# Hybrid layer: pooling, gated linear attention, cross-attention and convolutional SwiGLU feed-forward

A Trainium2 kernel in Tile, and a series of changes to it. Each change is traced through the code, then its result is given.

The kernel runs one layer over 1024 tokens in two blocks of 512: pooling and gated linear attention, cross-attention to 256 memory tokens, then a convolutional SwiGLU feed-forward whose up-projection is mostly done by Strassen products. Each fp32 operand of `mm3` is split into a high and a low float32r part, and `mm3` adds three matmuls into one PSUM bank. Most matmul work sits in generators queued in `plan`; `weave` and `fill` interleave their steps with the vector, scalar and GpSimd chains by the costs that both sides yield. Projection weights come through `Stream` in job order, from a raw tile into `whi` and `wlo` tiles. Semaphores and slots follow from the order of the code, and the copies of `wunit` and the loads of `dma` and `bcast_row` traced while `starting` is non-empty are also kept in program order.

## The inputs

The reference program's inputs, by name, type and shape:

~~~text
x: float32 [1, 1024, 1024]
mem: float32 [1, 256, 1024]
norm_mix_w: float32 [1, 1024]
w_in: float32 [1, 1024, 2064]
pool_w: float32 [1, 4, 128, 128]
pool_scale: float32 [1, 512]
gk_w2: float32 [1, 16, 256]
gk_b: float32 [1, 256]
gla_norm_w: float32 [1, 128]
w_out: float32 [1, 1024, 1024]
norm_xattn_w: float32 [1, 1024]
norm_mem_w: float32 [1, 1024]
xattn_wq: float32 [1, 1024, 1024]
xattn_wkv: float32 [1, 1024, 2048]
xattn_wo: float32 [1, 1024, 1024]
norm_ffn_w: float32 [1, 1024]
ffn_w_up: float32 [1, 1024, 5632]
ffn_conv_w: float32 [1, 3, 5632]
ffn_conv_b: float32 [1, 5632]
ffn_w_down: float32 [1, 2816, 1024]
norm_final_w: float32 [1024]
~~~

## The kernel

This version passes the check below.

~~~python
from contextlib import ExitStack
import concourse.bass as bass
import concourse.tile as tile
from concourse import mybir
from concourse.masks import make_identity
from concourse._compat import with_exitstack
F32 = mybir.dt.float32
F32R = mybir.dt.float32r
AF = mybir.ActivationFunctionType
ALU = mybir.AluOpType
AX = mybir.AxisListType
PSUM = bass.MemoryType.PSUM
P = 128
T = 1024
D = 1024
KT = D // P
TB = 512
NB = T // TB
M = 256
DFF = 2816
NF = DFF // P
EPS = 1e-6
WINDOWS = (2, 4, 8, 16)
HALO = 16
OFF_Q, OFF_K, OFF_V, OFF_R = 512, 768, 1024, 1552
class Pair:
    def __init__(self, hi, lo):
        self.hi, self.lo = hi, lo
    def __getitem__(self, idx):
        return Pair(self.hi[idx], self.lo[idx])
@with_exitstack
def hybrid_layer(ctx: ExitStack, tc: tile.TileContext, x, mem, norm_mix_w, w_in, pool_w, pool_scale,
                 gk_w2, gk_b, gla_norm_w, w_out, norm_xattn_w, norm_mem_w, wq, wkv, wo,
                 norm_ffn_w, w_up, conv_w, conv_b, w_down, norm_final_w, out):
    nc = tc.nc
    const = ctx.enter_context(tc.tile_pool(name="const", bufs=1))
    big = ctx.enter_context(tc.tile_pool(name="big", bufs=40))
    wts = ctx.enter_context(tc.tile_pool(name="wts", bufs=4))
    tmp = ctx.enter_context(tc.tile_pool(name="tmp", bufs=6))
    small = ctx.enter_context(tc.tile_pool(name="small", bufs=8))
    first = ExitStack()
    mixc = first.enter_context(tc.tile_pool(name="mixc", bufs=1))
    psA = first.enter_context(tc.tile_pool(name="psA", bufs=5, space=PSUM))
    psB = first.enter_context(tc.tile_pool(name="psB", bufs=3, space=PSUM))
    uid = [0]
    psum_open = [True]
    def nm(s):
        uid[0] += 1
        return f"{s}{uid[0]}"
    def f4(*shape):
        return big.tile([P, *shape], F32, tag="big", name=nm("f"))
    def r4(*shape):
        return big.tile([P, *shape], F32R, tag="big", name=nm("r"))
    def t2(n=528):
        return tmp.tile([P, n], F32, tag="tmp", name=nm("t"))
    def sc(n):
        return small.tile([P, n], F32, tag="small", name=nm("s"))
    def bankA():
        return psA.tile([P, 512], F32, tag="psA", name=nm("pa"))
    def bankB():
        if not psum_open:
            return bankU()
        return psB.tile([P, 512], F32, tag="psB", name=nm("pb"))
    def mm3(ps, l, r, start, stop):
        nc.tensor.matmul(ps, l.hi, r.hi, start=start, stop=False)
        nc.tensor.matmul(ps, l.hi, r.lo, start=False, stop=False)
        nc.tensor.matmul(ps, l.lo, r.hi, start=False, stop=stop)
    def split(dst, src, scale=None):
        if scale is None:
            nc.scalar.activation(dst.hi, src, AF.Copy)
            nc.vector.tensor_tensor(dst.lo, src, dst.hi.bitcast(F32), ALU.subtract)
        else:
            nc.scalar.activation(dst.hi, src, AF.Copy, scale=scale)
            nc.vector.scalar_tensor_tensor(dst.lo, src, scale, dst.hi.bitcast(F32), ALU.mult, ALU.subtract)
    def cols(src, c0):
        return chunk((src[:, c0:c0 + P].rearrange("(k p) c -> p k c", p=P), KT, P))
    def rows(src, k0, nk, c0, n):
        return chunk((src[k0 * P:(k0 + nk) * P, c0:c0 + n].rearrange("(k p) c -> p k c", p=P), nk, n))
    def wunit(src, a, b):
        w = Pair(wts.tile([P, a, b], F32R, tag="whi", name=nm("wh")),
                 wts.tile([P, a, b], F32R, tag="wlo", name=nm("wl")))
        ia = nc.scalar.activation(w.hi, src, AF.Copy)
        ib = nc.vector.tensor_tensor(w.lo, src, w.hi.bitcast(F32), ALU.subtract)
        if starting:
            tc.keep_in_program_order(ia)
            tc.keep_in_program_order(ib)
        return w
    def chunk(spec):
        src, a, b, roomy = *spec, early[0]
        raw = []
        def issue():
            if not raw:
                raw.append(f4(a, b) if roomy else wts.tile([P, a, b], F32, tag="wraw", bufs=2, name=nm("wr")))
                dma(raw[0], src)
        if roomy:
            issues.append(issue)
        def unit(half):
            issue()
            return wunit(raw[0][:, half * (a // 2):(half + 1) * (a // 2), :], a // 2, b)
        return [lambda: unit(0), lambda: unit(1)]
    early, issues = [False], []
    class Stream:
        AHEAD = 2
        def __init__(self):
            self.make, self.units, self.pos = [], [], 0
        def load(self, upto):
            while len(self.units) < min(upto, len(self.make)):
                self.units.append(self.make[len(self.units)]())
        def take(self, ahead=AHEAD):
            self.load(self.pos + 1 + ahead)
            w, self.units[self.pos] = self.units[self.pos], None
            self.pos += 1
            return w
    ws = Stream()
    starting = [True]
    class Job:
        def __init__(self, specs, gen):
            self.specs, self.gen, self.done, self.open, self.limit = specs, gen, False, False, None
    plan = []
    def job(specs, gen):
        j = Job(specs, gen)
        for c in specs:
            ws.make.extend(c)
        plan.append(j)
        return j
    def step():
        if not plan or not plan[0].open:
            return None
        j = plan[0]
        if j.limit is not None:
            if j.limit == 0:
                return None
            j.limit -= 1
        if not hasattr(j.gen, "__next__"):
            j.gen = j.gen()
        for cost in j.gen:
            return cost
        j.done = True
        plan.pop(0)
        return 0.0
    def fill(us):
        while us > 0:
            c = step()
            if c is None:
                return
            us -= c
    def finish(j):
        while not j.done:
            plan[0].open, plan[0].limit = True, None
            step()
    def weave(chain):
        for us in chain:
            fill(us)
    def proj_feat(ps, h, n=TB):
        for k in range(KT):
            if k % 4 == 0:
                w = ws.take()
            mm3(ps, w[:, k % 4, :], h.k(k), k == 0, k == KT - 1)
            yield n * 3 / 2400
    def proj_tok(banks, feat, nk, step_k, n):
        for kc in range(0, nk, step_k // 2):
            w = ws.take()
            for i, ps in enumerate(banks):
                for kk in range(step_k // 2):
                    a = feat.k(kc + kk)
                    mm3(ps, a[:, i * P:(i + 1) * P], w[:, kk, :], kc + kk == 0, kc + kk == nk - 1)
                    yield n * 3 / 2400
    class Feat:
        def __init__(self, n, nk=KT):
            self.per = 1024 // n
            self.hi = [r4(self.per, n) for _ in range(nk // self.per)]
            self.lo = [r4(self.per, n) for _ in range(nk // self.per)]
        def k(self, k):
            return Pair(self.hi[k // self.per][:, k % self.per, :], self.lo[k // self.per][:, k % self.per, :])
        def put(self, k0, nk, c0, n, src, scale=None):
            for j in range(0, nk, self.per):
                m = min(self.per, nk)
                t, o = (k0 + j) // self.per, (k0 + j) % self.per
                split(Pair(self.hi[t][:, o:o + m, c0:c0 + n], self.lo[t][:, o:o + m, c0:c0 + n]),
                      src[:, j:j + m, :], scale)
    class Parts:
        def __init__(self):
            self.parts = []
        def k(self, k):
            return self.parts[k // 2].k(k % 2)
    ident = const.tile([P, P], F32, name="ident")
    make_identity(nc, ident)
    halfneg = const.tile([P, 4], F32, name="halfneg")
    nc.gpsimd.memset(halfneg, -0.5)
    def dma(dst, src):
        ins = nc.sync.dma_start(out=dst, in_=src)
        if starting:
            tc.keep_in_program_order(ins)
    def bcast_row(src, q=nc.gpsimd):
        w = f4(D)
        ins = q.dma_start(out=w, in_=src.partition_broadcast(P))
        if starting:
            tc.keep_in_program_order(ins)
        return w
    def load_x(t):
        xt = f4(D)
        dma(xt, x[t * P:(t + 1) * P, :])
        return xt
    def normed(xt, wb):
        y = f4(D)
        ss = sc(1)
        nc.scalar.activation(y, xt, AF.Square, accum_out=ss)
        nc.gpsimd.tensor_scalar(ss, ss, 1.0 / D, EPS, ALU.mult, ALU.add)
        rs = sc(1)
        nc.gpsimd.tensor_tensor(rs, ss, halfneg[:, 0:1], ALU.pow)
        nc.vector.scalar_tensor_tensor(y, xt, rs, wb, ALU.mult, ALU.mult)
        return y
    def put_T(xn, feat, c0):
        for q in range(2):
            ps = bankB()
            for j in range(4):
                nc.tensor.transpose(ps[:, j * P:(j + 1) * P], xn[:, (4 * q + j) * P:(4 * q + j + 1) * P], ident)
            feat.put(4 * q, 4, c0, P, ps.rearrange("p (k c) -> p k c", k=4))
    def norm_feat(tiles, wb, feat, lead=5.0):
        ahead = normed(tiles[0](), wb)
        yield lead
        for i in range(len(tiles)):
            xn = ahead
            if i + 1 < len(tiles):
                ahead = normed(tiles[i + 1](), wb)
            put_T(xn, feat, i * P)
            yield 4.0
    hmix = [None, None]
    vv, gl, kf, qf, rr, mixs = ([None, None] for _ in range(6))
    def vg_job(b):
        def gen():
            v = vv[b] = [f4(2, 512), f4(2, 512)]
            g = gl[b] = t2(64).rearrange("p (t c) -> p t c", t=4)
            for half in range(2):
                banks = [bankA() for _ in range(4)]
                yield from proj_tok([ps[:, 0:264] for ps in banks], hmix[b], KT, 4, 264)
                for i, ps in enumerate(banks):
                    vt = v[i // 2][:, i % 2, :]
                    if half == 0:
                        nc.scalar.activation(vt[:, 0:264], ps[:, 0:264], AF.Copy)
                    else:
                        nc.vector.tensor_copy(g[:, i, :], ps[:, 248:264])
                        nc.scalar.activation(vt[:, 264:512], ps[:, 0:248], AF.Copy)
        return job([rows(w_in, kc, 4, OFF_V + half * 264, 264) for half in range(2) for kc in (0, 4)], gen)
    def feat_job(src, c0, nf, h, evac, n=TB):
        def gen():
            for f in range(nf):
                ps = bankA()
                yield from proj_feat(ps[:, 0:n], h(), n)
                evac(f, ps[:, 0:n])
        return job([cols(src, c0 + f * P) for f in range(nf)], gen)
    def kq_job(b, off, dst):
        def evac(f, ps):
            if f == 0:
                dst[b] = f4(2, TB)
            nc.scalar.activation(dst[b][:, f, :], ps, AF.Copy)
        return feat_job(w_in, off, 2, lambda: hmix[b], evac)
    def r_job(b):
        def evac(f, ps):
            if f == 0:
                rr[b] = [f4(2, TB), f4(2, TB)]
            nc.scalar.activation(rr[b][f // 2][:, f % 2, :], ps, AF.Copy)
        return feat_job(w_in, OFF_R, 4, lambda: hmix[b], evac)
    def pool_mm(b, g, pooled):
        ps = bankB()
        nc.tensor.matmul(ps, poolw[:, g, :], pooled[:, 0:TB], start=True, stop=True)
        split(mixs[b].k(g), ps, pscale(g))
    def pool_job(b):
        def gen():
            pend = None
            for g, w in enumerate(WINDOWS):
                ps = bankA()
                yield from proj_feat(ps, hmix[b])
                pt = t2()
                nc.vector.tensor_copy(pt[:, 0:HALO], phalo[:, g, :])
                nc.scalar.activation(pt[:, HALO:], ps, AF.Copy)
                if b + 1 < NB:
                    nc.vector.tensor_copy(phalo[:, g, :], pt[:, TB:])
                s, o = pt, 0
                for j in range(g + 1):
                    d = 1 << j
                    o += d
                    s2 = t2()
                    nc.vector.tensor_tensor(s2[:, o:], s[:, o:], s[:, o - d:TB + HALO - d], ALU.add)
                    s = s2
                pooled = s2 = t2()
                nc.vector.scalar_tensor_tensor(pooled[:, 0:TB], s[:, HALO:], 1.0 / w, pt[:, HALO:], ALU.mult,
                                               ALU.subtract)
                if b == 0:
                    nc.vector.tensor_tensor(pooled[:, 0:w], s[:, HALO:HALO + w], invcnt[:, 0:w], ALU.mult)
                    nc.vector.tensor_tensor(pooled[:, 0:w], pooled[:, 0:w], pt[:, HALO:HALO + w], ALU.subtract)
                if pend:
                    pool_mm(*pend)
                    yield 0.9
                pend = (b, g, pooled)
            yield from spare(5.0)
            pool_mm(*pend)
        return job([cols(w_in, g * P) for g in range(4)], gen)
    def spare(us):
        return
        yield
    xres = [None] * 8
    def tok_job(src, feat, b, c0, n, reload=False, by_tile=False):
        sk = 1024 // n
        def gen():
            if by_tile:
                us = [ws.take(0) for _ in range(KT // (sk // 2))]
                for i in range(4):
                    ps = bankA()
                    for k in range(KT):
                        mm3(ps[:, 0:n], feat().k(k)[:, i * P:(i + 1) * P], us[k // (sk // 2)][:, k % (sk // 2), :],
                            k == 0, k == KT - 1)
                        yield n * 3 / 2400
                    xr = xres[4 * b + i][:, c0:c0 + n]
                    nc.vector.tensor_tensor(xr, ps[:, 0:n], xr, ALU.add)
                return
            banks = [bankA() for _ in range(4)]
            yield from proj_tok([ps[:, 0:n] for ps in banks], feat(), KT, sk, n)
            if reload:
                for i in range(4):
                    xres[4 * b + i] = load_x(4 * b + i)
            for i in range(4):
                xr = xres[4 * b + i][:, c0:c0 + n]
                nc.vector.tensor_tensor(xr, banks[i][:, 0:n], xr, ALU.add)
        return job([rows(src, kc, sk, c0, n) for kc in range(0, KT, sk)], gen)
    mem_t = Pair(None, None)
    att = {}
    def kmem_evac(f, ps):
        if f == 0:
            att["K"] = Feat(M)
        att["K"].put(f, 1, 0, M, ps.unsqueeze(1))
    def vmem_gen():
        V = att["V"] = [Pair(r4(D), r4(D)) for _ in range(2)]
        for half in range(2):
            banks = [bankA() for _ in range(2)]
            yield from proj_tok(banks, att["m"], KT, 2, 512)
            for i in range(2):
                split(V[i][:, half * 512:(half + 1) * 512], banks[i])
    hx, oo = [None, None], [None, None]
    def q_job(b, hd):
        def evac(f, ps):
            if f == 0:
                att["q", b, hd] = Feat(TB, 2)
            att["q", b, hd].put(f, 1, 0, TB, ps.unsqueeze(1), 0.0625)
        return feat_job(wq, hd * 256, 2, lambda: hx[b], evac)
    J = {}
    early[0] = True
    J["km"] = feat_job(wkv, 0, 8, lambda: att["m"], kmem_evac, M)
    J["vm"] = job([rows(wkv, kc, 2, D + half * 512, 512) for half in range(2) for kc in range(0, KT, 2)], vmem_gen)
    early[0] = False
    for b in range(NB):
        J["vg", b] = vg_job(b)
        J["k", b] = kq_job(b, OFF_K, kf)
        J["q", b] = kq_job(b, OFF_Q, qf)
        J["r", b] = r_job(b)
        J["p", b] = pool_job(b)
        for c0 in (0, 512):
            J["wout", b, c0] = tok_job(w_out, lambda b=b: mixs[b], b, c0, 512, c0 == 0)
    for hd in range(4):
        J["xq", 0, hd] = q_job(0, hd)
    for hd in range(4):
        J["xq", 1, hd] = q_job(1, hd)
        J["wo", 0, hd] = tok_job(wo, lambda: oo[0], 0, hd * 256, 256)
    J["wo", 1, 0] = tok_job(wo, lambda: oo[1], 1, 0, 512)
    J["wo", 1, 512] = tok_job(wo, lambda: oo[1], 1, 512, 256)
    J["wo", 1, 768] = tok_job(wo, lambda: oo[1], 1, 768, 256, by_tile=True)
    def allow(*keys):
        for k in keys:
            J[k].open = True
    def load_m(i):
        mt = f4(D)
        dma(mt, mem[i * P:(i + 1) * P, :])
        return mt
    mts = [load_m(0)]
    wb_mem = bcast_row(norm_mem_w, nc.sync)
    mts.append(load_m(1))
    att["m"] = Feat(M)
    xn = [normed(mts[i], wb_mem) for i in range(2)]
    ws.load(4)
    xts = [load_x(0)]
    wb_mix = bcast_row(norm_mix_w, nc.sync)
    for i in range(1, 4):
        issues[i + 1]()
        xts.append(load_x(i))
    put_T(xn[0], att["m"], 0)
    put_T(xn[1], att["m"], P)
    hmix[0] = Feat(TB)
    tm = mixc.tile([P, 130], F32, name="tm")
    nc.gpsimd.memset(tm, 0.0)
    nc.gpsimd.memset(tm[0:64, 0:64], -0.0625)
    nc.gpsimd.memset(tm[64:128, 64:128], 0.0625)
    nc.gpsimd.memset(tm[0:64, 128:129], 0.0625)
    nc.gpsimd.memset(tm[64:128, 129:130], 0.0625)
    nc.gpsimd.affine_select(out=tm[0:64, 0:64], in_=tm[0:64, 0:64], pattern=[[-1, 64]], compare_op=ALU.is_gt,
                            fill=0.0, base=0, channel_multiplier=1)
    nc.gpsimd.affine_select(out=tm[64:128, 64:128], in_=tm[64:128, 64:128], pattern=[[1, 64]],
                            compare_op=ALU.is_ge, fill=0.0, base=0, channel_multiplier=-1)
    invcnt = mixc.tile([P, 16], F32, name="invcnt")
    for t in range(16):
        nc.gpsimd.memset(invcnt[:, t:t + 1], 1.0 / (t + 1))
    glT = mixc.tile([17, TB], F32, name="glT")
    nc.gpsimd.memset(glT, 1.0)
    qbd = mixc.tile([P, 2, 2, P], F32, name="qbd")
    nc.gpsimd.memset(qbd, 0.0)
    state = mixc.tile([P, 2, P], F32, name="state")
    phalo = mixc.tile([P, 4, HALO], F32, name="phalo")
    nc.gpsimd.memset(phalo, 0.0)
    rows_a = f4(P)
    rows_b = f4(P)
    nc.sync.dma_start(out=rows_a[0:88, :], in_=conv_w[0:2, :].rearrange("w (f p) -> (w f) p", p=P))
    nc.sync.dma_start(out=rows_b[0:44, :], in_=conv_w[2, :].rearrange("(f p) -> f p", p=P))
    nc.sync.dma_start(out=rows_b[44:88, :], in_=conv_b.rearrange("(f p) -> f p", p=P))
    nc.sync.dma_start(out=rows_b[88:92, :], in_=pool_scale.rearrange("(f p) -> f p", p=P))
    nc.sync.dma_start(out=rows_b[92:93, :], in_=gla_norm_w.rearrange("(f p) -> f p", p=P))
    gkw = mixc.tile([17, 256], F32, name="gkw")
    nc.sync.dma_start(out=gkw[0:16, :], in_=gk_w2)
    nc.sync.dma_start(out=gkw[16:17, :], in_=gk_b.rearrange("(o c) -> o c", o=1))
    poolw = mixc.tile([P, 4, P], F32, name="poolw")
    nc.sync.dma_start(out=poolw, in_=pool_w.rearrange("g c d -> c g d"))
    vec = const.tile([P, 181], F32, name="vec")
    def make_vec():
        ps = bankB()
        nc.tensor.transpose(ps[:, 0:88], rows_a[0:88, :], ident[0:88, 0:88])
        nc.tensor.transpose(ps[:, 88:181], rows_b[0:93, :], ident[0:93, 0:93])
        nc.vector.tensor_copy(vec, ps[:, 0:181])
    def cw(j, f):
        return vec[:, j * 44 + f:j * 44 + f + 1]
    def cb(f):
        return vec[:, 132 + f:133 + f]
    def pscale(g):
        return vec[:, 176 + g:177 + g]
    gnw = vec[:, 180:181]
    def gla(b):
        lg = f4(4, 256)
        ps = bankB()
        for i in range(4):
            nc.tensor.transpose(ps[0:16, i * P:(i + 1) * P], gl[b][:, i, :], ident)
        nc.vector.tensor_copy(glT[0:16, :], ps[0:16, :])
        yield 1.5
        zs = []
        for j in range(2):
            ps = bankB()
            for i in range(2):
                c = 2 * j + i
                nc.tensor.matmul(ps[:, i * 256:(i + 1) * 256], glT[:, c * P:(c + 1) * P], gkw, start=True, stop=True)
            a = t2(512)
            nc.scalar.activation(a, ps, AF.Abs)
            zs.append((ps, a))
        for ps, a in zs:
            nc.scalar.activation(a, a, AF.Exp, scale=-1.0)
        for ps, a in zs:
            nc.scalar.activation(a, a, AF.Ln, bias=1.0)
        for j, (ps, a) in enumerate(zs):
            nc.vector.scalar_tensor_tensor(lg[:, 2 * j:2 * j + 2, :].rearrange("p t c -> p (t c)"), ps, 0.0, a,
                                           ALU.min, ALU.subtract)
        yield 8.0
        v, k, q = vv[b], kf[b], qf[b]
        pend = None
        for c in range(4):
            first = b == 0 and c == 0
            cs = slice(c * P, (c + 1) * P)
            vc = v[c // 2][:, c % 2, :]
            ps = bankB()
            gm = ps[:, 0:260].rearrange("p (h i) -> p h i", h=2)
            for hp in range(2):
                nc.tensor.matmul(gm[:, hp, :], lg[:, c, hp * P:(hp + 1) * P], tm, start=True, stop=True)
            e1 = t2(260).rearrange("p (h i) -> p h i", h=2)
            nc.scalar.activation(e1, gm, AF.Exp)
            kk = t2(512)
            ks = kk[:, 0:256].rearrange("p (h i) -> p h i", h=2)
            kt = kk[:, 256:512]
            nc.scalar.activation(ks, gm[:, :, 0:P], AF.Exp, scale=-1.0)
            qs = qbd
            for hh in range(2):
                ps_ = slice(64 * hh, 64 * hh + 64)
                nc.vector.scalar_tensor_tensor(qs[ps_, :, hh, :], q[ps_, :, cs], 0.125, e1[ps_, :, 0:P],
                                               ALU.mult, ALU.mult)
            nc.vector.tensor_tensor(ks, ks, k[:, :, cs], ALU.mult)
            if not first:
                for hp in range(2):
                    nc.vector.tensor_scalar(state[:, hp, :], state[:, hp, :], e1[:, hp, P:P + 1], None, ALU.mult)
            if pend:
                pend()
            yield 3.5
            ps = bankB()
            for hp in range(2):
                nc.tensor.matmul(ps[:, hp * 256:(hp + 1) * 256], ks[:, hp, :],
                                 qs[:, hp, :, :].rearrange("p h i -> p (h i)"), start=True, stop=True)
            st = t2(512)
            nc.scalar.activation(st, ps, AF.Copy)
            st3 = st.rearrange("p (h i) -> p h i", h=4)
            nc.gpsimd.affine_select(out=st3, in_=st3, pattern=[[0, 4], [1, P]], compare_op=ALU.is_ge, fill=0.0,
                                    base=0, channel_multiplier=-1)
            ps = bankB()
            for hp in range(2):
                nc.tensor.transpose(ps[:, hp * P:(hp + 1) * P], ks[:, hp, :], ident)
            nc.scalar.activation(kt, ps[:, 0:256], AF.Copy)
            yield 3.0
            po = bankB()
            for h in range(4):
                hp, hh = h // 2, h % 2
                o = po[:, h * P:(h + 1) * P]
                nc.tensor.matmul(o, st3[:, h, :], vc[:, h * P:(h + 1) * P], start=True, stop=first)
                if not first:
                    nc.tensor.matmul(o, qs[:, hp, hh, :], state[:, hp, :], start=False, stop=True)
            if not (b == NB - 1 and c == 3):
                ps = bankB()
                kv = ps.rearrange("p (h e) -> p h e", h=2)
                for hp in range(2):
                    nc.tensor.matmul(kv[:, hp, :], kt[:, hp * P:(hp + 1) * P], vc[:, hp * 256:(hp + 1) * 256],
                                     start=True, stop=True)
                for hh in range(2):
                    ps_ = slice(64 * hh, 64 * hh + 64)
                    kvd = kv[ps_, :, hh * P:(hh + 1) * P]
                    if first:
                        nc.vector.tensor_copy(state[ps_, :, :], kvd)
                    else:
                        nc.vector.tensor_tensor(state[ps_, :, :], kvd, state[ps_, :, :], ALU.add)
                for hp in range(2):
                    nc.vector.tensor_scalar(state[:, hp, :], state[:, hp, :], e1[:, hp, P + 1:P + 2], None, ALU.mult)
            on = t2(512)
            on3 = on.rearrange("p (h e) -> p h e", h=4)
            po3 = po.rearrange("p (h e) -> p h e", h=4)
            nc.scalar.activation(on, po, AF.Square)
            ss = sc(4)
            nc.vector.tensor_reduce(ss, on3, AX.X, ALU.add)
            nc.gpsimd.tensor_scalar(ss, ss, 1.0 / P, EPS, ALU.mult, ALU.add)
            rs = sc(4)
            nc.gpsimd.tensor_tensor(rs, ss, halfneg, ALU.pow)
            nc.vector.tensor_tensor(on3, po3, rs.unsqueeze(2).broadcast_to([P, 4, P]), ALU.mult)
            def close(on3=on3, c=c, cs=cs):
                finish(J["r", b])
                if c == 0:
                    for t in rr[b]:
                        nc.scalar.activation(t, t, AF.Silu)
                ps = bankB()
                for h in range(4):
                    nc.tensor.transpose(ps[:, h * P:(h + 1) * P], on3[:, h, :], ident)
                ps3 = ps.rearrange("p (h e) -> p h e", h=4)
                m = t2(512).rearrange("p (h e) -> p h e", h=4)
                for j in range(2):
                    nc.vector.scalar_tensor_tensor(m[:, 2 * j:2 * j + 2, :], ps3[:, 2 * j:2 * j + 2, :], gnw,
                                                   rr[b][j][:, :, cs], ALU.mult, ALU.mult)
                mixs[b].put(4, 4, c * P, P, m)
            pend = close
            yield 2.5
        yield 2.0
        pend()
    starting.clear()
    allow("km", "vm")
    weave(norm_feat([lambda i=i: xts[i] for i in range(4)], wb_mix, hmix[0], 5.0))
    make_vec()
    finish(J["vm"])
    mixs[0] = Feat(TB)
    finish(J["q", 0])
    allow(("r", 0), ("p", 0))
    J["wout", 0, 0].open, J["wout", 0, 0].limit = True, 16
    weave(gla(0))
    finish(J["p", 0])
    J["wout", 0, 0].limit = None
    allow(("wout", 0, 0), ("wout", 0, 512))
    hmix[1] = Feat(TB)
    weave(norm_feat([lambda i=i: load_x(4 + i) for i in range(4)], wb_mix, hmix[1]))
    finish(J["q", 1])
    mixs[1] = Feat(TB)
    allow(("r", 1), ("p", 1))
    wb_x = bcast_row(norm_xattn_w)
    J["wout", 1, 0].open, J["wout", 1, 0].limit = True, 16
    weave(gla(1))
    finish(J["p", 1])
    J["wout", 1, 0].limit = None
    allow(("wout", 1, 0), ("wout", 1, 512))
    hx[0] = Feat(TB)
    weave(norm_feat([lambda i=i: xres[i] for i in range(4)], wb_x, hx[0]))
    def attend(b, hd):
        q, K, V = att["q", b, hd], att["K"], att["V"]
        if hd == 0:
            oo[b] = Parts()
        pT = Feat(TB, 2)
        prs = []
        for i in range(2):
            ps = bankB()
            for t in range(2):
                ts_ = slice((2 * i + t) * P, (2 * i + t + 1) * P)
                for kk in range(2):
                    mm3(ps[:, t * M:(t + 1) * M], q.k(kk)[:, ts_], K.k(2 * hd + kk), kk == 0, kk == 1)
            ps3 = ps.rearrange("p (t m) -> p t m", t=2)
            mx = sc(2)
            nc.vector.tensor_reduce(mx, ps3, AX.X, ALU.max, negate=True)
            pr = t2(512)
            sm = sc(2)
            for t in range(2):
                nc.scalar.activation(pr[:, t * M:(t + 1) * M], ps3[:, t, :], AF.Exp,
                                     bias=mx[:, t:t + 1], accum_out=sm[:, t:t + 1])
            rc = sc(2)
            nc.vector.reciprocal(rc, sm)
            for t in range(2):
                nc.vector.tensor_scalar(pr[:, t * M:(t + 1) * M], pr[:, t * M:(t + 1) * M],
                                        rc[:, t:t + 1], None, ALU.mult)
            prs.append(pr)
            yield 1.5 + i
        for i in range(2):
            ps = bankB()
            for mc in range(2):
                for t in range(2):
                    nc.tensor.transpose(ps[:, (2 * mc + t) * P:(2 * mc + t + 1) * P],
                                        prs[i][:, t * M + mc * P:t * M + (mc + 1) * P], ident)
            pT.put(0, 2, 2 * i * P, 2 * P, ps.rearrange("p (j t) -> p j t", j=2))
            yield 1.5 + i
        o = Feat(TB, 2)
        oo[b].parts.append(o)
        for e in range(2):
            f = 2 * hd + e
            ps = bankA()
            for mc in range(2):
                mm3(ps, V[mc][:, f * P:(f + 1) * P], pT.k(mc), mc == 0, mc == 1)
            o.put(e, 1, 0, TB, ps.unsqueeze(1))
    finish(J["wout", 1, 512])
    allow(("xq", 0, 0))
    hx[1] = Feat(TB)
    weave(norm_feat([lambda i=i: xres[4 + i] for i in range(4)], wb_x, hx[1]))
    finish(J["xq", 0, 0])
    for hd in range(4):
        nxt = ("xq", 0, hd + 1) if hd < 3 else ("xq", 1, 0)
        allow(nxt)
        weave(attend(0, hd))
        finish(J[nxt])
    for hd in range(4):
        finish(J["xq", 1, hd])
        allow(("wo", 0, hd))
        weave(attend(1, hd))
    finish(J["wo", 0, 3])
    allow(("wo", 1, 0), ("wo", 1, 512), ("wo", 1, 768))
    wb_f = bcast_row(norm_ffn_w)
    H3 = [Feat(TB)]
    weave(norm_feat([lambda i=i: xres[i] for i in range(4)], wb_f, H3[0]))
    finish(J["wo", 1, 768])
    first.close()
    psU = ctx.enter_context(tc.tile_pool(name="psU", bufs=8, space=PSUM))
    psum_open.clear()
    bankU = lambda: psU.tile([P, 512], F32, tag="psU", name=nm("pu"))
    wsum = ctx.enter_context(tc.tile_pool(name="wsum", bufs=2))
    def s2():
        return wsum.tile([P, 512], F32, tag="wsum", name=nm("ws"))
    def asf(r):
        return r.bitcast(F32)
    FP = 2
    NPLAIN = 2
    HK = KT // 2
    gs = {}
    raws = [1]
    def conv(ps, f, halo, keep):
        if keep:
            h = sc(2)
            nc.vector.tensor_copy(h, ps[:, TB - 2:TB])
        c = t2(512)
        nc.scalar.activation(c, ps, AF.Identity, bias=cb(f), scale=cw(2, f))
        nc.vector.scalar_tensor_tensor(c[:, 1:], ps[:, 0:TB - 1], cw(1, f), c[:, 1:], ALU.mult, ALU.add)
        nc.vector.scalar_tensor_tensor(c[:, 2:], ps[:, 0:TB - 2], cw(0, f), c[:, 2:], ALU.mult, ALU.add)
        if halo is not None:
            nc.vector.scalar_tensor_tensor(c[:, 0:1], halo[:, 1:2], cw(1, f), c[:, 0:1], ALU.mult, ALU.add)
            nc.vector.scalar_tensor_tensor(c[:, 0:2], halo, cw(0, f), c[:, 0:2], ALU.mult, ALU.add)
        return (c, h) if keep else (c, None)
    def swiglu(f, b, cg, cv):
        nc.scalar.activation(cg, cg, AF.Silu)
        nc.vector.tensor_tensor(cg, cg, cv, ALU.mult)
        g = r4(2, TB)
        gs[f, b] = Pair(g[:, 0, :], g[:, 1, :])
        split(gs[f, b], cg)
    def up_plain(f):
        def gen():
            u, halo, c = {}, {}, {}
            order = [(i, b) for i in range(2) for b in range(NB)]
            if f == 0:
                order = [(i, b) for b in range(NB) for i in range(2)]
            for i, b in order:
                if b == 0:
                    u[i] = [ws.take(0), ws.take(0 if f == 0 else ws.AHEAD)]
                ps = bankU()
                for k in range(KT):
                    mm3(ps, u[i][k // HK][:, k % HK, :], H3[b].k(k), k == 0, k == KT - 1)
                    yield 0.65
                c[i, b], halo[i] = conv(ps, i * NF + f, halo.get(i), b == 0)
                if (1 - i, b) in c:
                    swiglu(f, b, c[0, b], c[1, b])
        return job([cols(w_up, (off + f) * P) for off in (0, NF)], gen)
    def strassen_units(f):
        st = {}
        def raw(i):
            raws[0] += 1
            pool, tag, bufs = (wsum, "wraw3", 1) if raws[0] % 3 == 0 else (wts, "wraw", 2)
            t = pool.tile([P, KT, P], F32, tag=tag, bufs=bufs, name=nm("wr"))
            c0 = (i * NF + f) * P
            dma(t, w_up[:, c0:c0 + P].rearrange("(k p) c -> p k c", p=P))
            return t[:, 0:HK, :], t[:, HK:KT, :]
        def v4():
            return s2().rearrange("p (k c) -> p k c", k=HK)
        def a11():
            st[11], st[12] = raw(0)
            return wunit(st[11], HK, P)
        def n2():
            st[21], st[22] = raw(1)
            st[1], st[2] = v4(), v4()
            nc.gpsimd.tensor_tensor(st[1], st[21], st[22], ALU.add)
            nc.gpsimd.tensor_tensor(st[2], st[1], st[11], ALU.subtract)
            return wunit(st[2], HK, P)
        def n3():
            st[3] = v4()
            nc.gpsimd.tensor_tensor(st[3], st[11], st[21], ALU.subtract)
            return wunit(st[3], HK, P)
        def n4():
            nc.gpsimd.tensor_tensor(st[2], st[12], st[2], ALU.subtract)
            return wunit(st[2], HK, P)
        return [a11, n2, lambda: wunit(st[12], HK, P), lambda: wunit(st[1], HK, P), n3, n4,
                lambda: wunit(st[22], HK, P)]
    def up_strassen(f, between=None):
        fg, fv = f, NF + f
        def gen():
            def product(B):
                w, ps = ws.take(), bankU()
                for k in range(HK):
                    mm3(ps, w[:, k, :], B(k), k == 0, k == HK - 1)
                    yield 0.65
                return ps
            def add(dst, ps, other):
                nc.vector.tensor_tensor(dst, ps, other, ALU.add)
            ps = yield from product(lambda k: H3[0].k(k))
            g0, u, w, v1 = t2(512), t2(512), None, None
            nc.scalar.activation(g0, ps, AF.Copy)
            ps = yield from product(lambda k: TT[2].k(k))
            add(u, ps, g0)
            ps = yield from product(lambda k: H3[0].k(HK + k))
            add(g0, ps, g0)
            cg0, hg = conv(g0, fg, None, True)
            if between:
                yield from between[1]()
            ps = yield from product(lambda k: TT[1].k(k))
            g1 = t2(512)
            add(g1, ps, u)
            ps = yield from product(lambda k: H3[1].k(k))
            v1 = t2(512)
            add(v1, ps, g1)
            add(u, ps, u)
            ps = yield from product(lambda k: H3[1].k(HK + k))
            add(g1, ps, g1)
            cg1, _ = conv(g1, fg, hg, False)
            ps = yield from product(lambda k: TT[4].k(k))
            add(u, ps, u)
            cv0, hv = conv(u, fv, None, True)
            swiglu(f, 0, cg0, cv0)
            cv1, _ = conv(v1, fv, hv, False)
            swiglu(f, 1, cg1, cv1)
        units = strassen_units(f)
        if between:
            return job([units[:3], *between[0], units[3:]], gen)
        return job([units], gen)
    def down_mm(ps, part, t, u):
        for i in range(FP):
            g = gs[part * FP + i, t // 4]
            mm3(ps, g[:, (t % 4) * P:(t % 4 + 1) * P], u[i][:, 0, :], i == 0, i == FP - 1)
            yield 0.65
    def down_norm(part):
        wb, y7, sq7 = bcast_row(norm_final_w), f4(D), sc(2)
        u = [ws.take(0) for _ in range(4)]
        for t in range(8):
            for half in range(2):
                hs = slice(half * 512, (half + 1) * 512)
                ps = bankU()
                yield from down_mm(ps, part, t, u[2 * half:])
                xr = xres[t][:, hs]
                nc.vector.tensor_tensor(xr, ps, xr, ALU.add)
                if t == 7:
                    nc.scalar.activation(y7[:, hs], xr, AF.Square, accum_out=sq7[:, half:half + 1])
            if t < 7:
                nc.sync.dma_start(out=out[t * P:(t + 1) * P, :], in_=normed(xres[t], wb))
        ss, rs = sc(1), sc(1)
        nc.gpsimd.tensor_tensor(ss, sq7[:, 0:1], sq7[:, 1:2], ALU.add)
        nc.gpsimd.tensor_scalar(ss, ss, 1.0 / D, EPS, ALU.mult, ALU.add)
        nc.gpsimd.tensor_tensor(rs, ss, halfneg[:, 0:1], ALU.pow)
        for half, q in enumerate((nc.sync, nc.scalar)):
            hs = slice(half * 512, (half + 1) * 512)
            nc.vector.scalar_tensor_tensor(y7[:, hs], xres[7][:, hs], rs, wb[:, hs], ALU.mult, ALU.mult)
            q.dma_start(out=out[7 * P:, hs], in_=y7[:, hs])
    def down(part):
        last = part == NF // FP - 1
        def gen():
            if last:
                yield from down_norm(part)
                return
            for half in range(2):
                u = [ws.take(0), ws.take()]
                for t in range(8):
                    ps = bankU()
                    yield from down_mm(ps, part, t, u)
                    xr = xres[t][:, half * 512:(half + 1) * 512]
                    nc.vector.tensor_tensor(xr, ps, xr, ALU.add)
        return [rows(w_down, part * FP, FP, half * 512, 512) for half in range(2)], gen
    plain = [up_plain(f) for f in range(NPLAIN)]
    up_strassen(2, down(0))
    up_strassen(3)
    for part in range(1, NF // FP):
        if 2 * part + 2 < NF:
            up_strassen(2 * part + 2)
        job(*down(part))
        if 2 * part + 3 < NF:
            up_strassen(2 * part + 3)
    TT = {i: None for i in (1, 2, 4)}
    def whole(feat, k):
        h = feat.k(k)
        r = t2(512)
        nc.gpsimd.tensor_tensor(r, asf(h.hi), asf(h.lo), ALU.add)
        return r
    def put1(feat, k, src):
        feat.put(k, 1, 0, TB, src.unsqueeze(1))
    def sums():
        for i in TT:
            TT[i] = Feat(TB, HK)
        for k in range(HK):
            b11, b12 = whole(H3[0], k), whole(H3[1], k)
            nc.vector.tensor_tensor(b11, b12, b11, ALU.subtract)
            put1(TT[1], k, b11)
            b22 = whole(H3[1], HK + k)
            nc.vector.tensor_tensor(b22, b22, b11, ALU.subtract)
            put1(TT[2], k, b22)
            b21 = whole(H3[0], HK + k)
            nc.vector.tensor_tensor(b21, b21, b22, ALU.subtract)
            put1(TT[4], k, b21)
            yield 5.0
    def sums3():
        for k in range(HK):
            b12, b22 = whole(H3[1], k), whole(H3[1], HK + k)
            nc.vector.tensor_tensor(b22, b22, b12, ALU.subtract)
            put1(H3[1], k, b22)
    ws.load(ws.pos + 2)
    H3.append(Feat(TB))
    plain[0].open = True
    n3 = norm_feat([lambda i=i: xres[4 + i] for i in range(4)], wb_f, H3[1])
    for us in n3:
        fill(min(us, 2.0))
    plain[1].open = True
    weave(sums())
    finish(plain[1])
    sums3()
    for j in list(plan):
        finish(j)
_INS = ["x", "mem", "norm_mix_w", "w_in", "pool_w", "pool_scale", "gk_w2", "gk_b", "gla_norm_w", "w_out",
        "norm_xattn_w", "norm_mem_w", "xattn_wq", "xattn_wkv", "xattn_wo", "norm_ffn_w", "ffn_w_up",
        "ffn_conv_w", "ffn_conv_b", "ffn_w_down", "norm_final_w"]
def kernel(**inputs):
    import numpy as _np
    import concourse.bacc as _bacc
    from concourse.bass_utils import run_bass_kernel_spmd as _run
    nc = _bacc.Bacc("TRN2", target_bir_lowering=False, num_devices=1)
    arrays, args = {}, []
    for name in _INS:
        a = _np.ascontiguousarray(inputs[name])
        if name != "norm_final_w":
            a = a.reshape(a.shape[1:])
        arrays[f"in_{name}_dram"] = a
        args.append(nc.dram_tensor(f"in_{name}_dram", a.shape, mybir.dt.from_np(a.dtype), kind="ExternalInput").ap())
    args.append(nc.dram_tensor("out_0_dram", (T, D), F32, kind="ExternalOutput").ap())
    with tile.TileContext(nc) as tc:
        hybrid_layer(tc, *args)
    r = _run(nc, [arrays], core_ids=[0])
    return r.results[0]["out_0_dram"].reshape(1, T, D)
~~~

## The check

Each version is built for the chip and then run in the instruction-level simulator with its race detector on. The run must end, and the outputs must be finite and agree with the reference within bounds. A version can fail by a data race (a PSUM bank conflict among them), a semaphore race, a deadlock, NaN or inf, wrong values, a read of memory that it has not written, or a refusal by the build. The simulator fills memory that was never written with NaN and refuses most reads of bytes that still belong to an earlier tile. Tile gives a tile its slot at its first write; tiles of one tag take their slots in the order in which the code first writes them, while other ready work may be reordered; a deadlock over slots is found when the kernel is built.

## Change 1, to the kernel above

~~~diff
--- before.py
+++ after.py
@@ -115,7 +115,7 @@
     starting = [True]
     class Job:
         def __init__(self, specs, gen):
-            self.specs, self.gen, self.done, self.open, self.limit = specs, gen, False, False, None
+            self.specs, self.gen, self.done, self.open = specs, gen, False, False
     plan = []
     def job(specs, gen):
         j = Job(specs, gen)
@@ -127,10 +127,6 @@
         if not plan or not plan[0].open:
             return None
         j = plan[0]
-        if j.limit is not None:
-            if j.limit == 0:
-                return None
-            j.limit -= 1
         if not hasattr(j.gen, "__next__"):
             j.gen = j.gen()
         for cost in j.gen:
@@ -146,7 +142,7 @@
             us -= c
     def finish(j):
         while not j.done:
-            plan[0].open, plan[0].limit = True, None
+            plan[0].open = True
             step()
     def weave(chain):
         for us in chain:
@@ -216,9 +212,9 @@
             for j in range(4):
                 nc.tensor.transpose(ps[:, j * P:(j + 1) * P], xn[:, (4 * q + j) * P:(4 * q + j + 1) * P], ident)
             feat.put(4 * q, 4, c0, P, ps.rearrange("p (k c) -> p k c", k=4))
-    def norm_feat(tiles, wb, feat, lead=5.0):
+    def norm_feat(tiles, wb, feat):
         ahead = normed(tiles[0](), wb)
-        yield lead
+        yield 3.0
         for i in range(len(tiles)):
             xn = ahead
             if i + 1 < len(tiles):
@@ -481,7 +477,7 @@
                     nc.vector.tensor_scalar(state[:, hp, :], state[:, hp, :], e1[:, hp, P:P + 1], None, ALU.mult)
             if pend:
                 pend()
-            yield 3.5
+            yield 3.0
             ps = bankB()
             for hp in range(2):
                 nc.tensor.matmul(ps[:, hp * 256:(hp + 1) * 256], ks[:, hp, :],
@@ -495,7 +491,7 @@
             for hp in range(2):
                 nc.tensor.transpose(ps[:, hp * P:(hp + 1) * P], ks[:, hp, :], ident)
             nc.scalar.activation(kt, ps[:, 0:256], AF.Copy)
-            yield 3.0
+            yield 2.5
             po = bankB()
             for h in range(4):
                 hp, hh = h // 2, h % 2
@@ -543,12 +539,12 @@
                                                    rr[b][j][:, :, cs], ALU.mult, ALU.mult)
                 mixs[b].put(4, 4, c * P, P, m)
             pend = close
-            yield 2.5
+            yield 2.0
         yield 2.0
         pend()
     starting.clear()
     allow("km", "vm")
-    weave(norm_feat([lambda i=i: xts[i] for i in range(4)], wb_mix, hmix[0], 5.0))
+    weave(norm_feat([lambda i=i: xts[i] for i in range(4)], wb_mix, hmix[0]))
     make_vec()
     finish(J["vm"])
     mixs[0] = Feat(TB)
~~~

The change removes the step limit from `Job`, `step` and `finish`, fixes the lead of `norm_feat` at 3.0, and lowers three of the costs that `gla` yields. Two things are to be checked: whether every matmul of the `wout` jobs opened before `weave(gla(b))` follows the write of the `mixs[b]` block it reads, and whether the remaining `limit` assignments and `norm_feat` calls fit the shortened definitions.

`pool_mm` writes blocks 0 to 3 of `mixs[b]`. `close` writes blocks 4 to 7, and its last call comes after the last yield of `gla`. One `wout` step issues one `mm3` for one of four banks, so steps 1 to 16 read blocks 0 to 3.

Job `r` has 32 steps of 0.64. The yields 1.5, 8.0, 3.0, 2.5 and 2.0 buy 3 + 13 + 5 + 4 + 4 = 29 of them, and the first `close` runs the rest in `finish(J["r", b])`. The next eight yields buy 5 + 4 + 4 + 5 + 4 + 4 + 5 + 4 = 35 steps, exactly those of `p`, three of which cost 0.9. Its closing step costs 0.0 and issues the last `pool_mm`. The two remaining yields of 2.0 give `wout` 4 + 4 = 8 steps, which read only blocks 0 and 1, already written. These costs are the same for both `b`.

The line `J["wout", 0, 0].limit = None` only sets an attribute of a plain object, which no line reads. All six `norm_feat` calls now pass three arguments.

Verdict: it passes the check.

Result: the version passed the check.

## Change 2, to the kernel above

~~~diff
--- before.py
+++ after.py
@@ -548,16 +548,14 @@
         pend()
     starting.clear()
     allow("km", "vm")
-    weave(norm_feat([lambda i=i: xts[i] for i in range(4)], wb_mix, hmix[0], 5.0))
+    weave(norm_feat([lambda i=i: xts[i] for i in range(4)], wb_mix, hmix[0]))
     make_vec()
     finish(J["vm"])
     mixs[0] = Feat(TB)
     finish(J["q", 0])
     allow(("r", 0), ("p", 0))
-    J["wout", 0, 0].open, J["wout", 0, 0].limit = True, 16
     weave(gla(0))
     finish(J["p", 0])
-    J["wout", 0, 0].limit = None
     allow(("wout", 0, 0), ("wout", 0, 512))
     hmix[1] = Feat(TB)
     weave(norm_feat([lambda i=i: load_x(4 + i) for i in range(4)], wb_mix, hmix[1]))
@@ -565,10 +563,8 @@
     mixs[1] = Feat(TB)
     allow(("r", 1), ("p", 1))
     wb_x = bcast_row(norm_xattn_w)
-    J["wout", 1, 0].open, J["wout", 1, 0].limit = True, 16
     weave(gla(1))
     finish(J["p", 1])
-    J["wout", 1, 0].limit = None
     allow(("wout", 1, 0), ("wout", 1, 512))
     hx[0] = Feat(TB)
     weave(norm_feat([lambda i=i: xres[i] for i in range(4)], wb_x, hx[0]))
~~~

The change stops opening the first `wout` job of each block, under a limit of 16 steps, while `gla` runs, and leaves the first `norm_feat` lead to its default. Two things are to be checked: whether all of `mixs[b]` is written before the `wout` jobs of that block read it, and whether those jobs finish updating `xres` before the `norm_feat` calls into `hx` read it.

A `Job` starts with `open` False, and `step` returns `None` while `plan[0]` is not open. After `finish(J["q", 0])` the plan is headed by `r`, `p` and `wout`, and `allow(("r", 0), ("p", 0))` opens only the first two. Inside `gla`, `finish(J["r", b])` stops once `r` is done, so it does not reach `wout`. Four `close` calls write blocks 4 to 7 of `mixs[0]`, 128 columns each, and the last runs before `weave(gla(0))` returns. `finish(J["p", 0])` issues any `pool_mm` left for blocks 0 to 3. Only then does `allow(("wout", 0, 0), ("wout", 0, 512))` admit the 32 `mm3` calls of each job. Block 1 has the same lines with index 1.

The job at column 0 loads `xres` and adds columns 0 to 511; the job at 512 adds the rest. Block 0's pair precedes `q` of block 1 in the plan, so `finish(J["q", 1])` completes it ahead of the pass into `hx[0]`. That pass overlaps only block 1's pair, which touches `xres[4]` to `xres[7]`. `finish(J["wout", 1, 512])` completes it ahead of `hx[1]`.

Verdict: it passes the check.

Result: the version passed the check.

## Change 3, to the kernel above

~~~diff
--- before.py
+++ after.py
@@ -74,18 +74,22 @@
             nc.vector.scalar_tensor_tensor(dst.lo, src, scale, dst.hi.bitcast(F32), ALU.mult, ALU.subtract)
     def cols(src, c0):
         return chunk((src[:, c0:c0 + P].rearrange("(k p) c -> p k c", p=P), KT, P))
-    def rows(src, k0, nk, c0, n):
-        return chunk((src[k0 * P:(k0 + nk) * P, c0:c0 + n].rearrange("(k p) c -> p k c", p=P), nk, n))
-    def wunit(src, a, b):
-        w = Pair(wts.tile([P, a, b], F32R, tag="whi", name=nm("wh")),
-                 wts.tile([P, a, b], F32R, tag="wlo", name=nm("wl")))
+    def rows(src, k0, nk, c0, n, roomy=False):
+        return chunk((src[k0 * P:(k0 + nk) * P, c0:c0 + n].rearrange("(k p) c -> p k c", p=P), nk, n), roomy)
+    def wunit(src, a, b, roomy=False):
+        if roomy:
+            t = r4(2, a, b)
+            w = Pair(t[:, 0], t[:, 1])
+        else:
+            w = Pair(wts.tile([P, a, b], F32R, tag="whi", name=nm("wh")),
+                     wts.tile([P, a, b], F32R, tag="wlo", name=nm("wl")))
         ia = nc.scalar.activation(w.hi, src, AF.Copy)
         ib = nc.vector.tensor_tensor(w.lo, src, w.hi.bitcast(F32), ALU.subtract)
         if starting:
             tc.keep_in_program_order(ia)
             tc.keep_in_program_order(ib)
         return w
-    def chunk(spec):
+    def chunk(spec, lasting=False):
         src, a, b, roomy = *spec, early[0]
         raw = []
         def issue():
@@ -96,7 +100,7 @@
             issues.append(issue)
         def unit(half):
             issue()
-            return wunit(raw[0][:, half * (a // 2):(half + 1) * (a // 2), :], a // 2, b)
+            return wunit(raw[0][:, half * (a // 2):(half + 1) * (a // 2), :], a // 2, b, lasting)
         return [lambda: unit(0), lambda: unit(1)]
     early, issues = [False], []
     class Stream:
@@ -211,11 +215,14 @@
         nc.vector.scalar_tensor_tensor(y, xt, rs, wb, ALU.mult, ALU.mult)
         return y
     def put_T(xn, feat, c0):
+        pss = []
         for q in range(2):
             ps = bankB()
             for j in range(4):
                 nc.tensor.transpose(ps[:, j * P:(j + 1) * P], xn[:, (4 * q + j) * P:(4 * q + j + 1) * P], ident)
-            feat.put(4 * q, 4, c0, P, ps.rearrange("p (k c) -> p k c", k=4))
+            pss.append(ps.rearrange("p (k c) -> p k c", k=4))
+            feat.put(4 * q, 4, c0, P, pss[q])
+        return pss
     def norm_feat(tiles, wb, feat, lead=5.0):
         ahead = normed(tiles[0](), wb)
         yield lead
@@ -300,20 +307,23 @@
         return
         yield
     xres = [None] * 8
-    def tok_job(src, feat, b, c0, n, reload=False, by_tile=False):
+    tiles = [0]
+    def tile_job(src, feat, b, c0):
+        def gen():
+            us = [ws.take(0) for _ in range(8)]
+            for i in range(4):
+                for h in range(2):
+                    ps = bankA()
+                    for k in range(KT):
+                        mm3(ps[:, 0:256], feat().k(k)[:, i * P:(i + 1) * P], us[4 * h + k // 2][:, k % 2, :],
+                            k == 0, k == KT - 1)
+                        yield 0.32
+                    xr = xres[4 * b + i][:, c0 + h * 256:c0 + (h + 1) * 256]
+                    nc.vector.tensor_tensor(xr, ps[:, 0:256], xr, ALU.add)
+        return job([rows(src, kc, 4, c0 + h * 256, 256, h == 1) for h in range(2) for kc in (0, 4)], gen)
+    def tok_job(src, feat, b, c0, n, reload=False):
         sk = 1024 // n
         def gen():
-            if by_tile:
-                us = [ws.take(0) for _ in range(KT // (sk // 2))]
-                for i in range(4):
-                    ps = bankA()
-                    for k in range(KT):
-                        mm3(ps[:, 0:n], feat().k(k)[:, i * P:(i + 1) * P], us[k // (sk // 2)][:, k % (sk // 2), :],
-                            k == 0, k == KT - 1)
-                        yield n * 3 / 2400
-                    xr = xres[4 * b + i][:, c0:c0 + n]
-                    nc.vector.tensor_tensor(xr, ps[:, 0:n], xr, ALU.add)
-                return
             banks = [bankA() for _ in range(4)]
             yield from proj_tok([ps[:, 0:n] for ps in banks], feat(), KT, sk, n)
             if reload:
@@ -323,7 +333,6 @@
                 xr = xres[4 * b + i][:, c0:c0 + n]
                 nc.vector.tensor_tensor(xr, banks[i][:, 0:n], xr, ALU.add)
         return job([rows(src, kc, sk, c0, n) for kc in range(0, KT, sk)], gen)
-    mem_t = Pair(None, None)
     att = {}
     def kmem_evac(f, ps):
         if f == 0:
@@ -362,8 +371,7 @@
         J["xq", 1, hd] = q_job(1, hd)
         J["wo", 0, hd] = tok_job(wo, lambda: oo[0], 0, hd * 256, 256)
     J["wo", 1, 0] = tok_job(wo, lambda: oo[1], 1, 0, 512)
-    J["wo", 1, 512] = tok_job(wo, lambda: oo[1], 1, 512, 256)
-    J["wo", 1, 768] = tok_job(wo, lambda: oo[1], 1, 768, 256, by_tile=True)
+    J["wo", 1, 512] = tile_job(wo, lambda: oo[1], 1, 512)
     def allow(*keys):
         for k in keys:
             J[k].open = True
@@ -630,11 +638,11 @@
         allow(("wo", 0, hd))
         weave(attend(1, hd))
     finish(J["wo", 0, 3])
-    allow(("wo", 1, 0), ("wo", 1, 512), ("wo", 1, 768))
+    allow(("wo", 1, 0), ("wo", 1, 512))
     wb_f = bcast_row(norm_ffn_w)
     H3 = [Feat(TB)]
     weave(norm_feat([lambda i=i: xres[i] for i in range(4)], wb_f, H3[0]))
-    finish(J["wo", 1, 768])
+    finish(J["wo", 1, 512])
     first.close()
     psU = ctx.enter_context(tc.tile_pool(name="psU", bufs=8, space=PSUM))
     psum_open.clear()
@@ -645,7 +653,7 @@
     def asf(r):
         return r.bitcast(F32)
     FP = 2
-    NPLAIN = 2
+    NPLAIN = 1
     HK = KT // 2
     gs = {}
     raws = [1]
@@ -796,6 +804,8 @@
                     nc.vector.tensor_tensor(xr, ps, xr, ALU.add)
         return [rows(w_down, part * FP, FP, half * 512, 512) for half in range(2)], gen
     plain = [up_plain(f) for f in range(NPLAIN)]
+    for f in range(NPLAIN, 2):
+        up_strassen(f)
     up_strassen(2, down(0))
     up_strassen(3)
     for part in range(1, NF // FP):
@@ -837,9 +847,8 @@
     n3 = norm_feat([lambda i=i: xres[4 + i] for i in range(4)], wb_f, H3[1])
     for us in n3:
         fill(min(us, 2.0))
-    plain[1].open = True
     weave(sums())
-    finish(plain[1])
+    finish(plain[0])
     sums3()
     for j in list(plan):
         finish(j)
~~~

The change replaces the last two `wo` jobs by `tile_job`, some of whose split weights live in `big`, makes block 1 a Strassen job, and has `put_T` return its banks. Two things are to be checked: whether the `wraw` and `wraw3` turns taken by `raws` leave `down(0)` a slot inside `up_strassen(2, down(0))`, and whether `sums` and `sums3` complete before `up_strassen(1)` reads `TT` and `H3[1]`.

`raws` starts at 1, and a count divisible by 3 takes `wraw3`; any other takes one of the two `wraw` slots. `up_strassen(1)` now uses counts 2 and 3. `up_strassen(2, down(0))` gets 4 and 5, so `raw(0)` and `raw(1)` hold both `wraw` slots. Its stream order is `a11`, `n2`, the `st[12]` unit, four units of `down(0)`, then `st[1]`, `n3`, `n4`, `st[22]`.

The first `down(0)` unit needs a `wraw` slot for its load. `raw(1)` is freed only after `wunit(st[22], HK, P)`, whose `whi` tile must be first written after those of the four `down(0)` units. `raw(0)` is freed only after `n3` reads `st[11]`. But `n3` writes `st[3]`, a third `wsum` tile for two slots, held by `st[1]` and `st[2]`. `st[1]` waits for its own `wunit`, again behind `down(0)` in `whi`. Each wait leads back to the `down(0)` load, and the circle is closed.

The second place holds: `up_strassen(1)` is never opened before the final loop, which follows `weave(sums())`, `finish(plain[0])` and `sums3()`. The build stops on the slots.

Verdict: it deadlocks.

Result: the version deadlocked.

~~~text
DeadlockException: Deadlock detected!
Tile wr1262_6587 (needed by I-6588, InstDMACopy from kernel.py::195) is waiting for a slot of tag 'wraw' of pool 'wts' (bufs=2); all of that tag's slots are held by wr1241_6495, wr1246_6521.
Tile ws1286_6709 (needed by I-6710, InstTensorTensor from kernel.py::717) is waiting for a slot of tag 'wsum' of pool 'wsum' (bufs=2); all of that tag's slots are held by ws1247_6523, ws1248_6524.
Tile wr1348_7021 (needed by I-7022, InstDMACopy from kernel.py::195) is waiting for a slot of tag 'wraw3' of pool 'wsum' (bufs=1); all of that tag's slots are held by wr1305_6819.
If the tiles on a line above must be live at the same time, raise bufs= for their tag or give some of them another tag.
  line 871, in kernel: with tile.TileContext(nc) as tc:
~~~
